# Hybrid attention decoder with top-two mixture of experts and final norm

A Trainium2 kernel in Tile, and a series of changes to it. Each change is traced through the code, then its result is given.

After the attention blocks, `moe` routes 256 tokens to two of 32 experts and walks the experts in 16 pairs. For each pair, `gather` builds one-hot tiles on the Vector engine and uses matmuls to collect up to `CAP` = 64 tokens per expert into `xe`, with gates in `gw`; the pair's matmuls then run gate, up and down, and the result is added into `ht`. Expert weights stream by DMA into raw tiles drawn in rotation from the pools listed in `self.order`, requested `ahead` entries early by `load`. `overflow` is a conditional block with a loop over all 32 experts for tokens ranked 64 or higher, after which a final norm scales `ht` and stores it. The framework derives waits from tile accesses, and a tile's slot passes on only when all accesses to the earlier tile are done.

## The inputs

The reference program's inputs, by name, type and shape:

~~~text
x: float32 [1, 256, 1024]
p: float32 [2, 1, 256, 256]
positions: int32 [1, 256]
g_ffn1: float32 [2, 1024]
g_mix: float32 [2, 1024]
g_ffn2: float32 [2, 1024]
g_ple: float32 [2, 1024]
ffn1_w_in: float32 [2, 1024, 5632]
ffn1_w_out: float32 [2, 2816, 1024]
ffn2_w_in: float32 [2, 1024, 5632]
ffn2_w_out: float32 [2, 2816, 1024]
ple_w_proj: float32 [2, 256, 1024]
ple_w_gate: float32 [2, 1024, 1024]
mla_w_in: float32 [1, 1024, 800]
mla_g_q_lat: float32 [1, 512]
mla_w_uq: float32 [1, 512, 1536]
mla_g_kv_lat: float32 [1, 256]
mla_w_ukv: float32 [1, 256, 2048]
mla_g_qn: float32 [1, 96]
mla_g_kn: float32 [1, 96]
mla_w_o: float32 [1, 1024, 1024]
fox_w_in: float32 [1, 1024, 3088]
fox_b_f: float32 [1, 16]
fox_g_qn: float32 [1, 64]
fox_g_kn: float32 [1, 64]
fox_w_o: float32 [1, 1024, 1024]
mix_norm_g_2: float32 [1, 1024]
w_in_2: float32 [1, 1024, 3592]
conv_a_w_2: float32 [1, 3, 512]
conv_a_norm_g_2: float32 [1, 512]
dn_conv_w_2: float32 [1, 4, 1536]
dn_a_log_2: float32 [1, 4]
dn_dt_bias_2: float32 [1, 4]
dn_norm_g_2: float32 [1, 128]
w_out_2: float32 [1, 1024, 1024]
ffn_norm_g_2: float32 [1, 1024]
router_group_w_2: float32 [1, 1024, 4]
router_expert_w_2: float32 [1, 1024, 32]
w_gate_2: float32 [1, 32, 1024, 512]
w_up_2: float32 [1, 32, 1024, 512]
w_down_2: float32 [1, 32, 512, 1024]
final_norm_g_2: float32 [1024]
~~~

## The kernel

This version passes the check below. Parts that the changes do not touch are left out, as marked.

~~~python
from contextlib import ExitStack
import numpy as np
import concourse.bass as bass
import concourse.tile as tile
from concourse import mybir
F32 = mybir.dt.float32
F32R = mybir.dt.float32r
BF16 = mybir.dt.bfloat16
I32 = mybir.dt.int32
AF = mybir.ActivationFunctionType
ALU = mybir.AluOpType
AX = mybir.AxisListType
PSUM = bass.MemoryType.PSUM
P = 128
T = 256
KD = 8
NFF = 22
EPS = 1e-6
CAP = 64
NWS = 4
MORE = (9, 3)
NEG = -1.0e30
_GV = [
# ... lines 24 to 28 left out
_RV = [("qrope", 32), ("krope", 32), ("bf", 16), ("dt", 4), ("alog", 4), ("invf", 16)]
_CV = [("ident", 128), ("ones", 128), ("triu", 128), ("tris", 128), ("cmask", 128),
       ("iota", CAP), ("rev", 8), ("rev4", 4)]
_C2 = [("ninf", 128), ("pinf", 128), ("lv0", 128), ("lvt", 6 * 128), ("sel", 2)]
_SW = [("kpe", 32), ("fox", 16), ("ba", 8), ("rt", 36)]
def _offs(cols):
    d, o = {}, 0
    for n, w in cols:
        d[n] = (o, w)
        o += w
    return d, o
GV, NGV = _offs(_GV)
RV, NRV = _offs(_RV)
CV, NCV = _offs(_CV)
C2, NC2 = _offs(_C2)
SW, NSW = _offs(_SW)
SHAPE = {"in": (8, 256), "out": (2, 1024), "proj": (2, 1024), "gate": (8, 256), "z": (8, 256), "uq": (4, 384),
# ... lines 46 to 74 left out
    def __init__(self, parts, nk, cols):
        self.parts, self.half, self.cols = parts, nk // 2, cols
    def _get(self, k, which):
        j = k % self.half
        return self.parts[k // self.half][which][:, j * self.cols:(j + 1) * self.cols]
    def hi(self, k):
        return self._get(k, 0)
    def lo(self, k):
        return self._get(k, 1)
class Pairs:
    def __init__(self, hi, lo):
        self.h, self.l = hi, lo
    def hi(self, k):
        return self.h[k // 2][:, k % 2]
    def lo(self, k):
        return self.l[k // 2][:, k % 2]
def bc_mid(a, n):
    return a.rearrange("p (o x) -> p o x", o=1).broadcast_to([a.shape[0], n, a.shape[1]])
def bc_last(a, n):
    return a.rearrange("p (x o) -> p x o", o=1).broadcast_to([a.shape[0], a.shape[1], n])
class Builder:
    def __init__(self, ctx, tc, ins, outs, stop=None):
# ... lines 97 to 99 left out
        self.cp = ep(tc.tile_pool(name="cp", bufs=1))
        self.pp = ep(tc.tile_pool(name="pp", bufs=1, space=PSUM))
# ... lines 102 to 106 left out
    def ring(self, n):
        pool = self.ctx.enter_context(self.tc.tile_pool(name=f"wr{len(self.rings)}", bufs=n, side="right"))
        self.rings.append((pool, n))
        self.order = [p for p, n in self.rings for _ in range(n)]
        self.at = -1
    def raw(self):
        self.at += 1
        return self.order[self.at % len(self.order)].tile([P, 2048], F32, tag="raw", name=self.nm("raw"))
    def open_dense(self):
        self.dense = ExitStack()
        ep, tc = self.dense.enter_context, self.tc
        self.xp = ep(tc.tile_pool(name="xp", bufs=1))
        self.ws = ep(tc.tile_pool(name="ws", bufs=NWS))
        self.sp = ep(tc.tile_pool(name="sp", bufs=2))
    def nm(self, s):
        self.n += 1
        return f"{s}{self.n}"
    def ps(self):
        return self.pp.tile([P, 512], F32, tag="b", name=self.nm("pb"), bufs=2)
    def psf(self):
        return self.pp.tile([P, 512], F32, tag="f", name=self.nm("pf"), bufs=2)
    def ps2(self):
        return self.pp.tile([P, 2, 512], F32, tag="a", name=self.nm("pa"), bufs=2)
    def load_consts(self):
        nc, cp = self.nc, self.cp
        self.gv = cp.tile([P, NGV], F32, name="gv")
        self.h = [cp.tile([P, 2, T], F32, name=f"h{i}") for i in range(4)]
        self.cv = cp.tile([P, NCV], F32, name="cv")
        self.rv = cp.tile([P, NRV], F32, name="rv")
        self.pos_i = cp.tile([P, 2], I32, name="pos_i")
# ... lines 137 to 144 left out
    def more_consts(self):
        nc, cp = self.nc, self.cp
        self.identb = cp.tile([P, P], BF16, name="identb")
        self.maskb = cp.tile([P, P], BF16, name="maskb")
# ... lines 149 to 153 left out
        for n, (o, wd) in SW.items():
            v = raw[:, KD * o:KD * (o + wd)].rearrange("p (k c) -> p k c", k=KD)
            if n == "rt":
                self.rw = cp.tile([P, KD, wd], F32, name="rw")
                o, w_ = GV["ffn2nd"]
                nc.vector.tensor_mul(self.rw, v, bc_last(self.gv[:, o:o + w_], wd))
            else:
                self.swhi[n] = self.xp.tile([P, KD, wd], F32R, name=f"swh_{n}")
                self.swlo[n] = self.xp.tile([P, KD, wd], F32R, name=f"swl_{n}")
                self.split(self.swhi[n], self.swlo[n], v)
    def c(self, n):
        o, w = CV[n]
        return self.cv[:, o:o + w]
    def g(self, n, i=0):
        o, w = GV[n]
        return self.gv[:, o + i:o + i + 1]
    def r(self, n):
        o, w = RV[n]
        return self.rv[:, o:o + w]
    def w(self, *key):
# ... lines 174 to 182 left out
        for s in range(2):
            hi = self.ws.tile([P, 1024], F32R, tag="whi", name=self.nm("whi"))
            lo = self.ws.tile([P, 1024], F32R, tag="wlo", name=self.nm("wlo"))
# ... lines 186 to 191 left out
    def on_pool(self, key, s):
        f, _, kind, i = key
        if kind in ("uq", "ukv"):
            return i > 0
        if kind == "qkv":
            return i > 2
        return kind == "wo" and s == 1 or f == "blk2" and kind not in ("dq", "wo") and s == 1
# ... lines 199 to 206 left out
    def tri(self, out, a, b, first, last, skip=False):
        nc = self.nc
        kw = dict(skip_group_check=skip)
        nc.tensor.matmul(out, a[0], b[0], start=first, stop=False, **kw)
        nc.tensor.matmul(out, a[0], b[1], start=False, stop=False, **kw)
        nc.tensor.matmul(out, a[1], b[0], start=False, stop=last, **kw)
    def rsqrt(self, pool, src, inv, tag, mult=None):
        nc = self.nc
        n = src.shape[1]
        t = [pool.tile([P, n], F32, tag=f"{tag}{i}", name=self.nm(tag)) for i in range(3)]
        m, r, u = t
        nc.vector.tensor_scalar(m, src, inv, EPS, ALU.mult, ALU.add)
        nc.vector.tensor_single_scalar(u.bitcast(I32), m.bitcast(I32), 1, ALU.logical_shift_right)
        nc.vector.tensor_scalar(r.bitcast(I32), u.bitcast(I32), -1, 0x5F3759DF, ALU.mult, ALU.add)
        for _ in range(3):
            nc.vector.tensor_mul(u, r, r)
            nc.vector.scalar_tensor_tensor(u, u, -0.5, m, ALU.mult, ALU.mult)
            nc.vector.scalar_tensor_tensor(r, u, 1.5, r, ALU.add, ALU.mult)
        if mult is not None:
            nc.vector.tensor_scalar(r, r, mult, None, ALU.mult)
        return r
    def tok_bc(self, out, col):
        self.nc.tensor.matmul(out, col.broadcast_to([P, P]), self.ident, start=True, stop=True)
    def xtiles(self):
        hi = [self.xp.tile([P, 2, T], F32R, tag=f"xh{i}", name=self.nm("xh")) for i in range(4)]
        lo = [self.xp.tile([P, 2, T], F32R, tag=f"xl{i}", name=self.nm("xl")) for i in range(4)]
        return Pairs(hi, lo)
    def prep(self, gname, bc=True):
        nc = self.nc
        X = self.xtiles()
        for k in range(KD):
            self.split(X.hi(k), X.lo(k), self.h[k // 2][:, k % 2], self.g(gname, k))
        acc = self.sp.tile([P, 512], F32, tag="sqa", name=self.nm("sqa"), bufs=1)
        for i in range(4):
# ... lines 241 to 244 left out
            sq = self.sp.tile([P, 512], F32, tag="sq", name=self.nm("sq"))
# ... lines 246 to 254 left out
        rB = self.sp.tile([P, T], F32, tag="rB", name=self.nm("rB"))
# ... lines 256 to 274 left out
    def ws_jobs(self, out, w, X, k0=0, cols=(0, 1), opens=True):
        jobs = []
        for n, s in enumerate(cols):
            c = slice(s * P, (s + 1) * P)
            jobs.append((out[:, n * T:(n + 1) * T], lambda k, c=c: (w.hi(k)[:, c], w.lo(k)[:, c]),
                         lambda k: (X.hi(k0 + k), X.lo(k0 + k)), opens and n == 0))
        return jobs
    def xs_job(self, out, w, X, t, c=None, k0=0, wk0=0, opens=True):
        ts = slice(t * P, (t + 1) * P)
        c = slice(None) if c is None else c
        return (out, lambda k: (X.hi(k0 + k)[:, ts], X.lo(k0 + k)[:, ts]),
                lambda k: (w.hi(wk0 + k)[:, c], w.lo(wk0 + k)[:, c]), opens)
    def small(self, n, X):
# ... lines 288 to 295 left out
        return pt[:, :2 * wd].rearrange("p (t c) -> p t c", t=2)
    def add_h(self, i, ps, scale=1.0):
        h = self.h[i].rearrange("p k t -> p (k t)")
        if scale == 1.0:
            self.nc.vector.tensor_add(h, ps, h)
        else:
            self.nc.vector.scalar_tensor_tensor(h, ps, scale, h, ALU.mult, ALU.add)
    def ffn(self, f, l):
        with self.tc.tile_pool(name="fp", bufs=2) as fp:
            self.ffn_(fp, f, l)
    def ffn_(self, fp, f, l):
# ... lines 307 to 323 left out
        for j in range(half):
# ... lines 325 to 331 left out
            tt = fp.tile([P, 4, T], F32, tag="tt", name=self.nm("tt"))
# ... lines 333 to 335 left out
            ahi = fp.tile([P, 512], F32R, tag="ahi", name=self.nm("ahi"), bufs=4)
            alo = fp.tile([P, 512], F32R, tag="alo", name=self.nm("alo"), bufs=4)
# ... lines 338 to 343 left out
    def ple_load(self, pool, l):
        raw = self.raw()
        self.nc.scalar.dma_start(raw[:, :512], self.ins["pT"][l])
        hi = pool.tile([P, 2, T], F32R, tag="phi", name=self.nm("phi"))
        lo = pool.tile([P, 2, T], F32R, tag="plo", name=self.nm("plo"))
        self.split(hi.rearrange("p k t -> p (k t)"), lo.rearrange("p k t -> p (k t)"), raw[:, :512])
        self.XP = Pairs([hi], [lo])
    def ple(self, l):
        with self.tc.tile_pool(name="fp", bufs=2) as fp:
            self.ple_(fp, l)
    def ple_(self, fp, l):
        nc = self.nc
        w = self.w("ple", l, "proj", 0)
        pps = fp.tile([P, 4, 512], F32, tag="pps", name=self.nm("pps"), bufs=1)
# ... lines 358 to 363 left out
        for i in range(4):
            o = self.psf()
            self.proj(self.ws_jobs(o, self.w("ple", l, "gate", i), X), KD, outer=i == 0)
            a = fp.tile([P, 512], F32, tag="pa", name=self.nm("pa"))
# ... lines 368 to 371 left out
    def attn_qk(self, pool, q, aug=None, scale=None):
        nc = self.nc
        kw = dict(skip_group_check=True)
        S = self.ps2()
# ... lines 376 to 388 left out
        mx = pool.tile([P, 2, 2], F32, tag="mx", name=self.nm("mx"))
        nb = pool.tile([P, 2, 2], F32, tag="nb", name=self.nm("nb"))
        rs = pool.tile([P, 2, 2], F32, tag="rs", name=self.nm("rs"))
# ... lines 392 to 398 left out
        p = pool.tile([P, 2, 3 * P], F32, tag="pr", name=self.nm("pr"))
# ... lines 400 to 408 left out
    def attn_pv(self, pool, p, v, o):
        nc = self.nc
        pT = pool.tile([P, 2, 3 * P], F32, tag="pT", name=self.nm("pT"))
# ... lines 412 to 439 left out
    def wo(self, key, X, hf, dh):
        w = self.w(key, 0, "wo", 2 * hf + dh)
        for i in range(2):
            o = self.psf()
            self.proj(self.ws_jobs(o, w, X, k0=4 * hf, cols=(2 * i, 2 * i + 1)), 4)
            self.add_h(2 * dh + i, o)
    def rope(self, pool, x, nh):
        nc = self.nc
        t = [pool.tile([P, 2, nh, 16], F32, tag=f"ro{nh}_{i}", name=self.nm("ro")) for i in range(4)]
# ... lines 449 to 456 left out
    def angles(self):
        nc, cp = self.nc, self.cp
        posf = cp.tile([P, 2], F32, name="posf")
        nc.vector.tensor_copy(posf, self.pos_i)
        ang = cp.tile([P, 2, 16], F32, name="ang")
# ... lines 462 to 471 left out
        for nme, shift in (("sin", 0.0), ("cos", 0.25)):
            k = cp.tile([P, 2, 16], F32, name=f"k_{nme}")
            y = cp.tile([P, 2, 16], F32, name=f"y_{nme}")
# ... lines 475 to 487 left out
    def mla(self):
        nc, tc = self.nc, self.tc
        with tc.tile_pool(name="mla", bufs=2) as mp, tc.tile_pool(name="mla1", bufs=1) as m1:
# ... lines 491 to 496 left out
            C = Pairs([m1.tile([P, 2, T], F32R, name=f"czh{i}") for i in range(3)],
                      [m1.tile([P, 2, T], F32R, name=f"czl{i}") for i in range(3)])
            sq = mp.tile([P, 6, T], F32, tag="big", name=self.nm("sqz"), bufs=1)
# ... lines 500 to 505 left out
            rl = m1.tile([P, 4], F32, name="rl")
            kpe = m1.tile([P, 2, 1, 32], F32, name="kpe")
            sp1 = m1.tile([P, 2], F32, name="sp1")
            def latent_norms():
# ... lines 510 to 518 left out
                r2 = m1.tile([P, 2], F32, name="r2")
                ms = m1.tile([P, 4], F32, name="ms")
# ... lines 521 to 525 left out
            def shared_key():
                for t in range(2):
                    nc.scalar.activation(kpe[:, t, 0], pk[:, t], AF.Copy, scale=rT[:, t:t + 1])
                    s3 = mp.tile([P, 32], F32, tag="s3", name=self.nm("s3"))
                    nc.scalar.activation(s3, kpe[:, t, 0], AF.Square, accum_out=sp1[:, t:t + 1])
                nc.vector.tensor_mul(kpe[:, :, 0], kpe[:, :, 0], bc_mid(self.r("krope"), 2))
                self.rope(m1, kpe, 1)
            O = self.xtiles()
            G = {}
            wkv = {}
            def proj_q(g):
# ... lines 537 to 539 left out
                q = mp.tile([P, 2, 4, 96], F32, tag="q", name=self.nm("q"), bufs=3)
# ... lines 541 to 548 left out
            def proj_kv(g):
                k_ = mp.tile([P, 2, 4, 96], F32, tag="k", name=self.nm("k"), bufs=3)
                v = mp.tile([P, 2, 256], F32, tag="v", name=self.nm("v"), bufs=3)
# ... lines 552 to 558 left out
            def norms(g):
                q, k_, _ = G[g]
                sq = mp.tile([P, 6, T], F32, tag="big", name=self.nm("sqh"), bufs=1).rearrange("p a b -> p (a b)")
                sq1 = sq[:, 0:768].rearrange("p (t h d) -> p t h d", t=2, h=4)
                sq2 = sq[:, 768:1280].rearrange("p (t h d) -> p t h d", t=2, h=4)
                ss = mp.tile([P, 2, 2, 4], F32, tag="ss", name=self.nm("ss"))
# ... lines 565 to 571 left out
                rq = mp.tile([P, 2, 4], F32, tag="rq", name=self.nm("rq"), bufs=3)
# ... lines 573 to 580 left out
            def trans(g):
                tr = []
                for src, gn in ((G[g][0], "mlaq"), (G[g][1], "mlak")):
                    d = mp.tile([96, 4, T], F32, tag=gn + "T", name=self.nm(gn))
# ... lines 585 to 597 left out
            def qk(p):
                g, jj = p // 2, p % 2
                tr = G[g][4]
                return self.attn_qk(mp, [(tr[0][:, 2 * jj + j], tr[1][:, 2 * jj + j]) for j in range(2)],
                                    scale=G[g][3][:, :, 2 * jj:2 * jj + 2])
            def pv(p, pr):
                v, jj = G[p // 2][2], p % 2
                self.attn_pv(mp, pr, lambda j, t: v[:, t, (2 * jj + j) * 64:(2 * jj + j + 1) * 64], (O.hi(p), O.lo(p)))
# ... lines 606 to 623 left out
    def fox(self):
        nc, tc = self.nc, self.tc
        with tc.tile_pool(name="fox", bufs=2) as mp, tc.tile_pool(name="fox1", bufs=1) as m1, \
                tc.tile_pool(name="foxd", bufs=1, space=bass.MemoryType.DRAM) as dp:
            X, _, rT = self.prep("mix_1", bc=False)
            cd = dp.tile([4, 16, T], F32, name="cd")
            aug = m1.tile([P, 2, 4, T], F32R, name="aug")
            nc.gpsimd.memset(aug.bitcast(F32), 1.0)
            def decay():
                pf = self.small("fox", X)
                f = m1.tile([P, 2, 16], F32, name="ff")
                fa = m1.tile([P, 2, 16], F32, name="ffa")
# ... lines 636 to 645 left out
                rows = [m1.tile([16, T], F32R, name=n) for n in ("chi", "clo", "nhi", "nlo")]
# ... lines 647 to 655 left out
            O = Pairs([m1.tile([P, 2, T], F32R, name=f"foh{i}") for i in range(4)],
                      [m1.tile([P, 2, T], F32R, name=f"fol{i}") for i in range(4)])
            G = {}
            def group(g):
                G[g] = {"qk": mp.tile([P, 2, 2, 4, 64], F32, tag="qk", name=self.nm("qk"), bufs=3),
                        "v": mp.tile([P, 2, 256], F32, tag="v", name=self.nm("v"), bufs=3)}
            def job(g, n):
                o = self.ps2()[:, 0] if g + n == 0 else self.psf()
                w = self.w("fox", 0, "qkv", 3 * g + n)
                return o, [self.xs_job(o[:, t * T:(t + 1) * T], w, X, t, opens=t == 0) for t in range(2)]
            def evac(g, n, o):
                for t in range(2):
                    dst = G[g]["v"][:, t] if n == 2 else G[g]["qk"][:, n, t].rearrange("p h d -> p (h d)")
                    nc.scalar.activation(dst, o[:, t * T:(t + 1) * T], AF.Copy, scale=rT[:, t:t + 1])
            def project(g, n, outer=False):
                if g not in G:
                    group(g)
                o, j = job(g, n)
                self.proj(j, KD, outer)
                evac(g, n, o)
            def norms(g):
                sq = mp.tile([P, 16, 64], F32, tag="big", name=self.nm("sqh"))
                q16 = G[g]["qk"].rearrange("p a t h d -> p (a t h) d")
                ss = mp.tile([P, 16], F32, tag="ss", name=self.nm("ss"))
# ... lines 680 to 684 left out
            def trans(g):
                tr = []
                for n, gn in ((0, "foxq"), (1, "foxk")):
                    d = mp.tile([P, 2, T], F32, tag=gn + "T", name=self.nm(gn))
# ... lines 689 to 700 left out
            def qk(p):
                g, jj = p // 2, p % 2
                tr = G[g]["tr"]
                rows = slice(32 * g, 32 * g + 4)
                return self.attn_qk(mp, [(tr[0][j * 64:(j + 1) * 64, jj], tr[1][j * 64:(j + 1) * 64, jj]) for j in range(2)],
                                    aug=lambda j: (aug[rows, 0, 2 * jj + j], aug[rows, 1, 2 * jj + j]))
            def pv(p, pr):
                v, jj = G[p // 2]["v"], p % 2
                self.attn_pv(mp, pr, lambda j, t: v[:, t, (2 * jj + j) * 64:(2 * jj + j + 1) * 64], (O.hi(p), O.lo(p)))
# ... lines 710 to 733 left out
    def blk2(self):
        nc, tc = self.nc, self.tc
        Y = None
        with tc.tile_pool(name="b2", bufs=2) as mp, tc.tile_pool(name="b21", bufs=1) as m1:
            c2 = m1.tile([P, NC2], F32, name="c2")
            nc.scalar.dma_start(c2, self.ins["c2"])
            cc = {n: c2[:, o:o + w_] for n, (o, w_) in C2.items()}
            X, rB, rT = self.prep("mix2")
            PAD = 3
            def h4(a):
                return a.rearrange("p (h k) -> p h k", h=4)
            def m512(n):
                return m1.tile([P, 512], F32, tag=n, name=n)
            def sm(n, w_=8):
                return m1.tile([P, w_], F32, name=n)
            def project(n, evac, outer=False):
                for i in range(2):
                    o = self.psf()
                    self.proj(self.ws_jobs(o, self.w("blk2", 0, n, i), X), KD, outer=outer and i == 0)
                    evac(i, o.rearrange("p (s t) -> p s t", s=2))
            def scaled(n, dst, outer=False):
                project(n, lambda i, o: nc.vector.tensor_mul(dst[:, 2 * i:2 * i + 2], o, bc_mid(rB, 2)), outer)
            def t4(a):
                return a.rearrange("p i (s t) -> p (i s) t", s=2)
            def padded(n, outer=False):
                cb = mp.tile([P, 4, PAD + T], F32, tag="cb", name=self.nm("cb"))
                nc.vector.memset(cb[:, :, 0:PAD], 0.0)
                scaled(n, cb[:, :, PAD:], outer)
                return cb
            def conv(y, cb, gname, k, first, stride):
                off = PAD + 1 - k
                for f in range(4):
                    nc.scalar.activation(y[:, f], cb[:, f, off:off + T], AF.Copy, scale=self.g(gname, first + f))
                    for j in range(1, k):
                        nc.vector.scalar_tensor_tensor(y[:, f], cb[:, f, off + j:off + j + T],
                                                       self.g(gname, stride * j + first + f), y[:, f], ALU.mult, ALU.add)
            def norm_cols(y, sel, ncol, inv, mult=None):
                pt = self.ps()
                for f in range(4):
                    for t in range(2):
                        c = (f * 2 + t) * ncol
                        nc.tensor.matmul(pt[:, c:c + ncol], y[:, f, t * P:(t + 1) * P], sel, start=True, stop=True)
                return self.rsqrt(mp, pt[:, :8 * ncol], inv, f"nc{ncol}", mult)
            def norm_bc(r):
                pb = self.ps2()
                pf = pb.rearrange("p i t -> p (i t)")
                for c in range(8):
                    self.tok_bc(pf[:, c * P:(c + 1) * P], r[:, c:c + 1])
                return t4(pb)
            def sq4():
                return m1.tile([P, 4, T], F32, tag="sq4", name=self.nm("sq4"))
            def front(ti, n, outer=False):
                cb = padded(n, outer)
                y = m1.tile([P, 4, T], F32, tag=n, name=n)
# ... lines 788 to 791 left out
                sq = sq4()
                nc.scalar.activation(sq, y, AF.Square)
                return y, sq
            def normed(y, sq, mult):
                r = norm_cols(sq, self.ones[:, :1], 1, 1.0, mult)
                nc.vector.tensor_mul(y, y, norm_bc(r))
            qT, sqq = front(0, "dq", True)
            pb = self.small("ba", X)
            beta, al, ab, ea = sm("beta"), sm("al"), sm("ab"), sm("ea", 4)
            for t in range(2):
                ts = slice(4 * t, 4 * t + 4)
                nc.vector.tensor_scalar(beta[:, ts], pb[:, t, 0:4], rT[:, t:t + 1], None, ALU.mult)
                nc.vector.scalar_tensor_tensor(al[:, ts], pb[:, t, 4:8], rT[:, t:t + 1], self.r("dt"), ALU.mult, ALU.add)
            normed(qT, sqq, 128.0 ** -0.5)
            kT, sqk = front(1, "dk")
            nc.vector.scalar_tensor_tensor(ab, al, -1.0, al, ALU.mult, ALU.max)
            nc.scalar.activation(ab, ab, AF.Exp, scale=-1.0)
            nc.scalar.activation(beta, beta, AF.Exp, scale=-1.0)
            nc.scalar.activation(ea, self.r("alog"), AF.Exp)
            nc.scalar.activation(ab, ab, AF.Ln, bias=1.0)
            nc.vector.tensor_scalar(beta, beta, 1.0, None, ALU.add)
            nc.vector.reciprocal(beta, beta)
            nc.vector.scalar_tensor_tensor(al, al, 0.0, ab, ALU.max, ALU.add)
            nc.vector.scalar_tensor_tensor(al.rearrange("p (t h) -> p t h", t=2), al.rearrange("p (t h) -> p t h", t=2),
                                           -1.0, bc_mid(ea, 2), ALU.mult, ALU.mult)
            pg = self.ps()
            nc.tensor.matmul(pg[:, :8], self.c("triu"), al, start=True, stop=True)
            gc, eg, kd = sm("gc"), sm("eg", 4), sm("kd", 4)
            nc.vector.tensor_copy(gc, pg[:, :8])
            normed(kT, sqk, None)
            dec, decT = [m512("dec0"), m512("dec1")], [m512("decT0"), m512("decT1")]
            egb = m512("egb")
            for t in range(2):
                G = self.ps()
# ... lines 826 to 838 left out
            for t in range(2):
                nc.scalar.activation(decT[t], decT[t], AF.Exp)
                nc.scalar.activation(dec[t], dec[t], AF.Exp, scale=-1.0)
            inT, XX = decT, [m1.tile([P, 2, 512], F32, name=f"XX{t}") for t in range(2)]
            L = dec
# ... lines 844 to 858 left out
            for t in range(2):
                l0 = mp.tile([P, 512], F32, tag="P2", name=self.nm("l0"))
# ... lines 861 to 866 left out
            for l in range(1, 7):
                for t in range(2):
# ... lines 869 to 872 left out
                    P2 = mp.tile([P, 512], F32, tag="P2", name=self.nm("P2"))
# ... lines 874 to 885 left out
            XT = [XX[t][:, 1] for t in range(2)]
# ... lines 887 to 898 left out
            nc.vector.tensor_mul(h4(qd), qT[:, :, P:T], h4(egb))
            be = sm("be", 4)
            nc.vector.tensor_mul(be, beta[:, 4:8], eg)
            def per_head(f):
# ... lines 903 to 908 left out
            vn0, S1 = [m1.tile([P, 512], F32, tag=f"dec{i}", name=n) for i, n in enumerate(("vn0", "S1"))]
            r1 = m1.tile([P, 512], F32, tag="egb", name="r1")
            vn1 = m1.tile([P, 512], F32, tag="kdec", name="vn1")
# ... lines 912 to 917 left out
            ah = m1.tile([P, 4, T], F32, name="ah")
# ... lines 919 to 921 left out
            ya = m1.tile([P, 4, T], F32, name="ya")
# ... lines 923 to 925 left out
            sz = m1.tile([P, 4, T], F32, tag="dq", name="sz")
            scaled("dz", sz)
            nc.scalar.activation(sz, sz, AF.Silu)
            sq = sq4()
            nc.scalar.activation(sq, ya, AF.Square)
            r = norm_cols(sq, cc["sel"], 2, 1.0 / 64)
            ex = m1.tile([P, 16, 64], F32, tag="sq4", name="ex")
# ... lines 933 to 939 left out
            Y = self.xtiles()
            for k in range(4):
                self.split(Y.hi(k), Y.lo(k), ya[:, k], self.g("convag", k))
            yb = m1.tile([P, 4, T], F32, tag="dv", name="yb")
            sq = sq4()
            for i in range(2):
# ... lines 946 to 954 left out
                pv = po.rearrange("p (s t) -> p s t", s=2)
                nc.scalar.activation(sq[:, 2 * i:2 * i + 2], pv, AF.Square)
                nc.vector.tensor_mul(yb[:, 2 * i:2 * i + 2], pv, sz[:, 2 * i:2 * i + 2])
            r = norm_cols(sq, self.ones[:, :1], 1, 1.0 / 128)
# ... lines 959 to 964 left out
    def moe(self):
        nc, tc = self.nc, self.tc
        with tc.tile_pool(name="moe", bufs=2) as mp, tc.tile_pool(name="moe1", bufs=1) as m1:
            def sm(shape, n):
                return m1.tile(shape, F32, name=n)
            gb = self.raw()
            nc.scalar.dma_start(gb[:, :1024], self.ins["gb"][:, 0:1024])
            self.ring(MORE[1])
            pl = self.ps2()[:, 0, 0:72].rearrange("p (t c) -> p t c", t=2)
# ... lines 974 to 978 left out
            for hf in range(2):
                for t in range(2):
# ... lines 981 to 984 left out
                    pts.append((t, hf, pt))
            ht = {}
            hg = m1.tile([P, 2, 1024], F32, name="hg")
            ssh = sm([P, 2, 2], "ssh")
            for t, hf, pt in pts:
                d = ht[t, hf] = self.h[2 * t + hf].rearrange("p k t -> p (k t)")
                nc.scalar.copy(d, pt)
            lg = sm([P, 2, 36], "lg")
            nc.vector.tensor_copy(lg, pl)
            def bl(a, n):
                return a.rearrange("p (t o) -> p t o", o=1).broadcast_to(list(a.shape) + [n])
# ... lines 996 to 998 left out
            def first_max(src, n, rev, pre):
                m, oh, mi = sm([P, 2], pre + "m"), sm([P, 2, n], pre + "oh"), sm([P, 2], pre + "mi")
                nc.vector.tensor_reduce(m, src, AX.X, ALU.max)
                nc.vector.tensor_tensor(oh, src, bl(m, n), ALU.is_equal)
# ... lines 1003 to 1007 left out
            gob = goh.rearrange("p t (g o) -> p t g o", o=1).broadcast_to([P, 2, 4, 8])
            sel, el = sm([P, 2, 4, 8], "sel"), sm([P, 2, 8], "el")
            nc.vector.tensor_mul(sel, el4, gob)
            nc.vector.tensor_reduce(el, sel.rearrange("p t g e -> p t e g"), AX.X, ALU.add)
            m1_, oh1 = first_max(el, 8, rev8, "e1")
            e2 = sm([P, 2, 8], "e2")
            nc.vector.scalar_tensor_tensor(e2, oh1, NEG, el, ALU.mult, ALU.add)
            m2_, oh2 = first_max(e2, 8, rev8, "e2")
            me, M = sm([P, 2, 8], "me"), sm([P, 2, 4, 8], "M")
            nc.vector.tensor_add(me, oh1, oh2)
            def eb(a):
                return a.rearrange("p t (o e) -> p t o e", o=1).broadcast_to([P, 2, 4, 8])
# ... lines 1020 to 1024 left out
            nc.tensor.matmul(pr[:, 32:64], self.c("tris"), Mf[:, 1], start=False, stop=True)
            rk = sm([P, 2, 32], "rk")
            nc.vector.scalar_tensor_tensor(rk, pr[:, :64].rearrange("p (t e) -> p t e", t=2), 1.0, Mf, ALU.add, ALU.mult)
            nc.vector.tensor_scalar(rk, rk, -1.0, None, ALU.add)
            for t, hf, _ in pts:
                nc.vector.tensor_mul(hg[:, t, hf * 512:(hf + 1) * 512], ht[t, hf], gb[:, hf * 512:(hf + 1) * 512])
            for t, hf, _ in pts:
                sq = mp.tile([P, 512], F32, tag="ea", name=self.nm("msq"))
                nc.scalar.activation(sq, ht[t, hf], AF.Square, accum_out=ssh[:, t, hf:hf + 1])
            ms = sm([P, 2], "ms")
            nc.vector.tensor_add(ms, ssh[:, :, 0], ssh[:, :, 1])
            rT = self.rsqrt(m1, ms, 1.0 / 1024, "mrT")
            ge, gp = sm([P, 2, 4], "ge"), sm([P, 2], "gp")
            nc.vector.tensor_sub(ge, gl, bl(gm, 4))
            x2, g1, g2 = sm([P, 2], "x2"), sm([P, 2], "g1"), sm([P, 2], "g2")
            nc.vector.tensor_sub(x2, m2_, m1_)
            nc.vector.tensor_mul(x2, x2, rT)
            nc.scalar.activation(x2, x2, AF.Exp)
            for t in range(2):
                nc.scalar.activation(ge[:, t], ge[:, t], AF.Exp, scale=rT[:, t:t + 1], accum_out=gp[:, t:t + 1])
            nc.vector.scalar_tensor_tensor(g1, x2, 1.0, gp, ALU.add, ALU.mult)
            nc.vector.reciprocal(g1, g1)
            nc.vector.tensor_mul(g2, g1, x2)
            ga, GA = sm([P, 2, 8], "ga"), sm([P, 2, 4, 8], "GA")
            nc.vector.tensor_mul(oh1, oh1, bl(g1, 8))
            nc.vector.tensor_mul(oh2, oh2, bl(g2, 8))
            nc.vector.tensor_add(ga, oh1, oh2)
            nc.vector.tensor_mul(GA, gob, eb(ga))
            GAf = GA.rearrange("p t g e -> p t (g e)")
            mx, m0, mi = sm([P, 1], "ovm"), sm([1, 1], "ovs"), m1.tile([1, 1], I32, name="ovi")
            nc.vector.tensor_reduce(mx, rk.rearrange("p t e -> p (t e)"), AX.X, ALU.max)
            pt = self.ps()
            nc.tensor.transpose(pt[:1, :P], mx, self.ident)
            nc.vector.tensor_reduce(m0, pt[:1, :P], AX.X, ALU.max)
            nc.vector.tensor_copy(mi, m0)
            top = nc.values_load(mi[0:1, 0:1], min_val=-1, max_val=T)
            iota = self.c("iota")
            loads, cur = [(e, kk) for pr_ in range(16) for kk in range(6) for e in (2 * pr_, 2 * pr_ + 1)], {}
            ahead = len(self.order) - 4
            def load(i):
                while len(cur) < min(len(loads), i + ahead):
                    e, kk = loads[len(cur)]
                    raw = self.raw()
                    nc.sync.dma_start(raw, self.ins["eall"][e * 6 + kk])
                    cur[len(cur)] = raw
                return cur[i]
            def gather(p):
                oh = mp.tile([P, 2, 2 * CAP], F32, tag="oh", name=self.nm("oh"))
                og = mp.tile([P, 2, 2 * CAP], F32, tag="og", name=self.nm("og"))
                for t in range(2):
                    for e in range(2):
                        c, sl = slice(2 * p + e, 2 * p + e + 1), slice(e * CAP, (e + 1) * CAP)
                        nc.vector.tensor_scalar(oh[:, t, sl], iota, rk[:, t, c], rT[:, t:t + 1], ALU.is_equal, ALU.mult)
                        nc.vector.tensor_scalar(og[:, t, sl], iota, rk[:, t, c], GAf[:, t, c], ALU.is_equal, ALU.mult)
                xe = mp.tile([P, KD, 2 * CAP], F32, tag="xe", name=self.nm("xe"))
                for hf in range(2):
                    px = (self.ps, self.psf)[hf]()
                    for k in range(4):
                        for t in range(2):
                            nc.tensor.matmul(px[:, k * P:(k + 1) * P], hg[:, t, (4 * hf + k) * P:(4 * hf + k + 1) * P],
                                             oh[:, t], start=t == 0, stop=t == 1)
                    d = xe[:, 4 * hf:4 * hf + 4].rearrange("p k s -> p (k s)")
                    if hf == 0:
                        nc.scalar.copy(d, px)
                    else:
                        nc.vector.tensor_copy(d, px)
                pw = self.ps()
                for t in range(2):
                    nc.tensor.transpose(pw[:, t * P:(t + 1) * P], og[:, t], self.ident)
                gw = mp.tile([P, T], F32, tag="gw", name=self.nm("gw"))
                nc.vector.tensor_copy(gw, pw[:, :T])
                return xe, gw
            def halves(i, e, s, q):
                return cur[i + e][:, s * 1024 + q * 512:s * 1024 + (q + 1) * 512]
            nxt = gather(0)
            for p in range(16):
                xe, gw = nxt
                c0 = 12 * p
                pgu = self.ps2()
                for kk in range(4):
                    load(c0 + 2 * kk + 1)
                    for s in range(2):
                        k = 2 * kk + s
                        for q in range(2):
                            for e in range(2):
                                nc.tensor.matmul(pgu[e * 64:(e + 1) * 64, q], xe[:, k, e * CAP:(e + 1) * CAP],
                                                 halves(c0 + 2 * kk, e, s, q), start=k == 0, stop=k == KD - 1)
                a = mp.tile([P, 512], F32, tag="ea", name=self.nm("ea"))
                nc.scalar.activation(a, pgu[:, 0], AF.Silu)
                nc.vector.tensor_mul(a, a, pgu[:, 1])
                if p < 15:
                    nxt = gather(p + 1)
                pt = self.psf()
                for k in range(4):
                    nc.tensor.transpose(pt[:, k * P:(k + 1) * P], a[:, k * P:(k + 1) * P], self.ident)
                aT = mp.tile([P, 512], F32, tag="eaT", name=self.nm("eaT"))
                nc.vector.tensor_copy(aT, pt)
                py = self.ps2()
                for kk in range(2):
                    load(c0 + 8 + 2 * kk + 1)
                    for s in range(2):
                        k = 2 * kk + s
                        for q in range(2):
                            for e in range(2):
                                nc.tensor.matmul(py[e * 64:(e + 1) * 64, q], aT[:, k * P + e * 64:k * P + (e + 1) * 64],
                                                 halves(c0 + 8 + 2 * kk, e, s, q), start=k == 0, stop=k == 3)
                for q in range(2):
                    y = mp.tile([P, 512], F32, tag="ey", name=self.nm("ey"))
                    nc.scalar.copy(y, py[:, q])
                    for t in range(2):
                        pc = (self.ps, self.psf)[t]()
                        nc.tensor.matmul(pc, gw[:, t * P:(t + 1) * P], y, start=True, stop=True)
                        nc.vector.tensor_add(ht[t, q], pc, ht[t, q])
            self.overflow(top, m1, mp, rk, GAf, hg, rT, ht)
            fg = self.raw()
            nc.sync.dma_start(fg[:, :1024], self.ins["gb"][:, 1024:2048])
            sf = sm([P, 2, 2], "sf")
            og = [[mp.tile([P, 512], F32, tag=n, name=self.nm("fo")) for n in ("ey", "eaT")] for _ in range(2)]
            for q in range(2):
                for t in range(2):
                    sq = mp.tile([P, 512], F32, tag="ea", name=self.nm("fsq"))
                    nc.scalar.activation(sq, ht[t, q], AF.Square, accum_out=sf[:, t, q:q + 1])
            for t in range(2):
                nc.gpsimd.tensor_tensor(og[t][1], ht[t, 1], fg[:, 512:1024], ALU.mult)
            ms = sm([P, 2], "fms")
            nc.vector.tensor_add(ms, sf[:, :, 0], sf[:, :, 1])
            r = self.rsqrt(m1, ms, 1.0 / 1024, "frT")
            for t in range(2):
                nc.vector.scalar_tensor_tensor(og[t][0], ht[t, 0], r[:, t:t + 1], fg[:, 0:512], ALU.mult, ALU.mult)
                nc.scalar.activation(og[t][1], og[t][1], AF.Copy, scale=r[:, t:t + 1])
                for q in range(2):
                    (nc.sync, nc.scalar)[q].dma_start(self.outs["out"][t * P:(t + 1) * P, q * 512:(q + 1) * 512], og[t][q])
    def overflow(self, top, m1, mp, rk, GAf, hg, rT, ht):
        nc, tc = self.nc, self.tc
        with tc.If(top >= CAP):
            ov = m1.tile([P, 2, 32], F32, name="ovg")
            nc.vector.tensor_scalar(ov, rk, float(CAP), None, ALU.is_ge)
            nc.vector.tensor_mul(ov, ov, GAf)
            hT = []
            for t in range(2):
                x = mp.tile([P, KD, P], F32, tag="xe", name=self.nm("ohT"))
                for hf in range(2):
                    hn = mp.tile([P, 512], F32, tag="ea", name=self.nm("ohn"))
                    nc.vector.tensor_scalar(hn, hg[:, t, hf * 512:(hf + 1) * 512], rT[:, t:t + 1], None, ALU.mult)
                    pt = self.ps()
                    for k in range(4):
                        nc.tensor.transpose(pt[:, k * P:(k + 1) * P], hn[:, k * P:(k + 1) * P], self.ident)
                    nc.vector.tensor_copy(x[:, 4 * hf:4 * hf + 4].rearrange("p k t -> p (k t)"), pt)
                hT.append(x)
            with tc.For_i(0, 32, 1) as e:
                def load(kk):
                    raw = self.raw()
                    nc.sync.dma_start(raw.rearrange("p (o c) -> p o c", o=1),
                                      self.ins["eall"][bass.ds(e * 6 + kk, 1)].rearrange("o p c -> p o c"))
                    return raw
                pgu = [self.ps2() for _ in range(2)]
                for kk in range(4):
                    raw = load(kk)
                    for s in range(2):
                        k = 2 * kk + s
                        for t in range(2):
                            for q in range(2):
                                nc.tensor.matmul(pgu[t][:, q], hT[t][:, k],
                                                 raw[:, s * 1024 + q * 512:s * 1024 + (q + 1) * 512],
                                                 start=k == 0, stop=k == KD - 1)
                aT = []
                for t in range(2):
                    a = mp.tile([P, 512], F32, tag="ea", name=self.nm("oa"))
                    nc.scalar.activation(a, pgu[t][:, 0], AF.Silu)
                    nc.vector.tensor_mul(a, a, pgu[t][:, 1])
                    pt = self.ps()
                    for k in range(4):
                        nc.tensor.transpose(pt[:, k * P:(k + 1) * P], a[:, k * P:(k + 1) * P], self.ident)
                    b = mp.tile([P, 512], F32, tag="eaT", name=self.nm("oaT"))
                    nc.vector.tensor_copy(b, pt)
                    aT.append(b)
                py = [self.ps2() for _ in range(2)]
                for kk in range(2):
                    raw = load(4 + kk)
                    for s in range(2):
                        k = 2 * kk + s
                        for t in range(2):
                            for q in range(2):
                                nc.tensor.matmul(py[t][:, q], aT[t][:, k * P:(k + 1) * P],
                                                 raw[:, s * 1024 + q * 512:s * 1024 + (q + 1) * 512],
                                                 start=k == 0, stop=k == 3)
                for t in range(2):
                    for q in range(2):
                        d = ht[t, q]
                        nc.vector.scalar_tensor_tensor(d, py[t][:, q], ov[:, t, bass.ds(e, 1)], d, ALU.mult, ALU.add)
    def run(self):
# ... lines 1216 to 1218 left out
        def stage(name, fn, *a):
            fn(*a)
            if self.stop == name:
                for i in range(4):
                    nc.sync.dma_start(self.outs["dbg"][:, 2 * i:2 * i + 2], self.h[i])
                self.dense.close()
                return True
            return False
        for l in range(2):
# ... lines 1228 to 1234 left out
            with self.tc.tile_pool(name="ph", bufs=1) as ph:
# ... lines 1236 to 1244 left out
def _f(a):
    return np.asarray(a)
def _kt(w):
    k, n = w.shape
    return w.reshape(k // P, P, n).transpose(1, 0, 2)
def pack(I):
    A = {}
# ... lines 1252 to 1258 left out
    def col(v):
        return v.reshape(-1, P).T
    gq, gk = _f(I["mla_g_qn"])[0], _f(I["mla_g_kn"])[0]
    one = np.ones(64, np.float32)
    gv = {"qlat": col(_f(I["mla_g_q_lat"])[0]), "kvlat": col(_f(I["mla_g_kv_lat"])[0]),
          "mlaq": cat([gq[:64], one])[:, None], "mlak": cat([gk[:64], one])[:, None],
          "foxq": np.tile(_f(I["fox_g_qn"])[0], 2)[:, None], "foxk": np.tile(_f(I["fox_g_kn"])[0], 2)[:, None],
# ... lines 1266 to 1277 left out
    rv = {"qrope": gq[64:], "krope": gk[64:], "bf": _f(I["fox_b_f"])[0], "dt": _f(I["dn_dt_bias_2"])[0],
          "alog": _f(I["dn_a_log_2"])[0], "invf": invf}
    A["gb"] = np.ascontiguousarray(np.broadcast_to(cat([_f(I["ffn_norm_g_2"])[0], _f(I["final_norm_g_2"])])[None], (P, 2048)))
    A["rv"] = np.ascontiguousarray(np.broadcast_to(cat([rv[n] for n, _ in _RV])[None], (P, NRV)))
    i = np.arange(P)
# ... lines 1283 to 1300 left out
    plan = stream_plan()
    wall = np.empty((len(plan), P, 2048), np.float32)
    for n, (f, l, kind, i) in enumerate(plan):
        if kind == "in":
# ... lines 1305 to 1343 left out
def kernel(**inputs):
# ... lines 1345 to 1348 left out
    ins = {n: nc.dram_tensor(f"in_{n}", a.shape, mybir.dt.from_np(a.dtype), kind="ExternalInput").ap()
           for n, a in arrays.items()}
    outs = {"out": nc.dram_tensor("out_0", (T, 1024), F32, kind="ExternalOutput").ap()}
    with tile.TileContext(nc) as tc:
        with ExitStack() as ctx:
            Builder(ctx, tc, ins, outs).run()
    r = run_bass_kernel_spmd(nc, [{f"in_{n}": a for n, a in arrays.items()}], core_ids=[0])
    return r.results[0]["out_0"].reshape(1, T, 1024)
~~~

## The check

Each version is built for the chip and then run in the instruction-level simulator with its race detector on. The run must end, and the outputs must be finite and agree with the reference within bounds. A version can fail by a data race (a PSUM bank conflict among them), a semaphore race, a deadlock, NaN or inf, wrong values, a read of memory that it has not written, or a refusal by the build. The simulator fills memory that was never written with NaN and refuses most reads of bytes that still belong to an earlier tile. Tile gives a tile its slot at its first write; tiles of one tag take their slots in the order in which the code first writes them, while other ready work may be reordered; a deadlock over slots is found when the kernel is built.

## Change 1, to the kernel above

This one passes the check and is taken as given; some later changes start from it.

~~~diff
--- before.py
+++ after.py
@@ -1096,10 +1096,18 @@
                 return xe, gw
             def halves(i, e, s, q):
                 return cur[i + e][:, s * 1024 + q * 512:s * 1024 + (q + 1) * 512]
+            fg = hg.rearrange("p t d -> p (t d)")
+            sf = sm([P, 2, 2], "sf")
             nxt = gather(0)
             for p in range(16):
+                c0 = 12 * p
+                if p == 15:
+                    load(c0)
+                    assert len(cur) == len(loads) and len(self.order) >= 18
+                    self.overflow(top, m1, mp, rk, GAf, hg, rT, ht)
+                    nxt = gather(p)
+                    nc.scalar.dma_start(fg[:, 0:1024], self.ins["gb"][:, 1024:2048])
                 xe, gw = nxt
-                c0 = 12 * p
                 pgu = self.ps2()
                 for kk in range(4):
                     load(c0 + 2 * kk + 1)
@@ -1112,7 +1120,7 @@
                 a = mp.tile([P, 512], F32, tag="ea", name=self.nm("ea"))
                 nc.scalar.activation(a, pgu[:, 0], AF.Silu)
                 nc.vector.tensor_mul(a, a, pgu[:, 1])
-                if p < 15:
+                if p < 14:
                     nxt = gather(p + 1)
                 pt = self.psf()
                 for k in range(4):
@@ -1135,25 +1143,19 @@
                         pc = (self.ps, self.psf)[t]()
                         nc.tensor.matmul(pc, gw[:, t * P:(t + 1) * P], y, start=True, stop=True)
                         nc.vector.tensor_add(ht[t, q], pc, ht[t, q])
-            self.overflow(top, m1, mp, rk, GAf, hg, rT, ht)
-            fg = self.raw()
-            nc.sync.dma_start(fg[:, :1024], self.ins["gb"][:, 1024:2048])
-            sf = sm([P, 2, 2], "sf")
-            og = [[mp.tile([P, 512], F32, tag=n, name=self.nm("fo")) for n in ("ey", "eaT")] for _ in range(2)]
-            for q in range(2):
-                for t in range(2):
-                    sq = mp.tile([P, 512], F32, tag="ea", name=self.nm("fsq"))
-                    nc.scalar.activation(sq, ht[t, q], AF.Square, accum_out=sf[:, t, q:q + 1])
-            for t in range(2):
-                nc.gpsimd.tensor_tensor(og[t][1], ht[t, 1], fg[:, 512:1024], ALU.mult)
+                        if p == 15:
+                            sq = mp.tile([P, 512], F32, tag="ea", name=self.nm("fsq"))
+                            nc.scalar.activation(sq, ht[t, q], AF.Square, accum_out=sf[:, t, q:q + 1])
+                            if q == 1:
+                                nc.gpsimd.tensor_tensor(ht[t, 1], ht[t, 1], fg[:, 512:1024], ALU.mult)
             ms = sm([P, 2], "fms")
             nc.vector.tensor_add(ms, sf[:, :, 0], sf[:, :, 1])
             r = self.rsqrt(m1, ms, 1.0 / 1024, "frT")
             for t in range(2):
-                nc.vector.scalar_tensor_tensor(og[t][0], ht[t, 0], r[:, t:t + 1], fg[:, 0:512], ALU.mult, ALU.mult)
-                nc.scalar.activation(og[t][1], og[t][1], AF.Copy, scale=r[:, t:t + 1])
+                nc.vector.scalar_tensor_tensor(ht[t, 0], ht[t, 0], r[:, t:t + 1], fg[:, 0:512], ALU.mult, ALU.mult)
+                nc.scalar.activation(ht[t, 1], ht[t, 1], AF.Copy, scale=r[:, t:t + 1])
                 for q in range(2):
-                    (nc.sync, nc.scalar)[q].dma_start(self.outs["out"][t * P:(t + 1) * P, q * 512:(q + 1) * 512], og[t][q])
+                    (nc.sync, nc.scalar)[q].dma_start(self.outs["out"][t * P:(t + 1) * P, q * 512:(q + 1) * 512], ht[t, q])
     def overflow(self, top, m1, mp, rk, GAf, hg, rT, ht):
         nc, tc = self.nc, self.tc
         with tc.If(top >= CAP):
~~~

## Change 2, on top of change 1

~~~diff
--- before.py
+++ after.py
@@ -1060,7 +1060,7 @@
             top = nc.values_load(mi[0:1, 0:1], min_val=-1, max_val=T)
             iota = self.c("iota")
             loads, cur = [(e, kk) for pr_ in range(16) for kk in range(6) for e in (2 * pr_, 2 * pr_ + 1)], {}
-            ahead = len(self.order) - 4
+            ahead = 14
             def load(i):
                 while len(cur) < min(len(loads), i + ahead):
                     e, kk = loads[len(cur)]
@@ -1120,7 +1120,7 @@
                 a = mp.tile([P, 512], F32, tag="ea", name=self.nm("ea"))
                 nc.scalar.activation(a, pgu[:, 0], AF.Silu)
                 nc.vector.tensor_mul(a, a, pgu[:, 1])
-                if p < 14:
+                if p < 15:
                     nxt = gather(p + 1)
                 pt = self.psf()
                 for k in range(4):
~~~

The change fixes `ahead` at 14 and lets pair 14 also call `gather(15)`, which is called again after `overflow`. Two things are to be checked: whether both `xe` slots can be released to `hT` after the earlier `gather(15)`, and whether `load(c0)` at the last pair has requested all of `loads` without `overflow` displacing unread raw tiles.

Pair 14 now calls `gather(15)`, and that `xe` is written by `nc.scalar.copy(d, px)` and `nc.vector.tensor_copy(d, px)`. No matmul reads it, because `nxt = gather(p)` at `p == 15` replaces the tuple before `xe, gw = nxt` unpacks it. Its slot is released once the two copies are done. The other slot belongs to pair 14's `xe`, whose matmuls are written before `overflow`. Both slots of tag `xe` come free for `hT`, and the second `gather(15)` takes one after the block. The unread `gw` is released in the same way, by its one copy.

Pair 14's last request is `load(179)`, which fills `cur` to min(192, 193) = 192. `load(c0)` asks for min(192, 194) and draws nothing, so `len(cur) == len(loads)` holds. Tiles 180 to 191 are unread and `overflow` draws six, 18 consecutive draws in a rotation asserted to hold at least 18. Each pool is asked for no more tiles than its slots, so no unread weight is displaced.

Verdict: it passes the check.

Result: the version passed the check.

## Change 3, on top of change 2

~~~diff
--- before.py
+++ after.py
@@ -1100,14 +1100,13 @@
             sf = sm([P, 2, 2], "sf")
             nxt = gather(0)
             for p in range(16):
+                xe, gw = nxt
                 c0 = 12 * p
                 if p == 15:
                     load(c0)
                     assert len(cur) == len(loads) and len(self.order) >= 18
                     self.overflow(top, m1, mp, rk, GAf, hg, rT, ht)
-                    nxt = gather(p)
                     nc.scalar.dma_start(fg[:, 0:1024], self.ins["gb"][:, 1024:2048])
-                xe, gw = nxt
                 pgu = self.ps2()
                 for kk in range(4):
                     load(c0 + 2 * kk + 1)
~~~

The change drops the `gather(p)` after `overflow` and takes `xe, gw` from `nxt` at the top of each iteration. Two things are to be checked: whether the two `hT` tiles of tag `xe` can get slots while the last pair's `xe` awaits its matmuls, and whether the load into `fg` follows every read of `hg`.

Tag `xe` has two slots, since pool `mp` is opened with `bufs=2`. Pair 14 calls `gather(15)`, and pair 15 unpacks that tile at the top of its iteration. Its readers are pair 15's gate and up matmuls, written after the `overflow` call, so it holds one slot when the block is reached. The block writes two `hT` tiles of tag `xe`, and both stay live through the loop over experts. One slot is free and two are needed.

The circle closes over PSUM. The held slot is released by pair 15's matmuls. They write a `pgu` from `self.ps2()`, tag `a`, and the block's own `pgu` and `py` tiles of that tag come earlier in the code and are first written earlier. The matmuls therefore wait for the block, the block waits for `xe`, and `xe` waits for the matmuls. The condition's value at run time does not matter, because slots are assigned at build.

The load into `fg` stands after every read of `hg`, but the schedule never reaches it.

Verdict: it deadlocks.

Result: the version deadlocked.

~~~text
DeadlockException: Deadlock detected!
Tile ohT2248_16450 (needed by I-16446, BassTileConditionalBlock from kernel.py::1160) is waiting for a slot of tag 'xe' of pool 'moe' (bufs=2); only 1 of that tag's slots is held (by xe2231_16374), but this control-flow block can't start until as many are free as its body uses.
If the tiles on a line above must be live at the same time, raise bufs= for their tag or give some of them another tag.
  line 1353, in kernel: with tile.TileContext(nc) as tc:
~~~

## Change 4, to the kernel above

~~~diff
--- before.py
+++ after.py
@@ -1060,7 +1060,7 @@
             top = nc.values_load(mi[0:1, 0:1], min_val=-1, max_val=T)
             iota = self.c("iota")
             loads, cur = [(e, kk) for pr_ in range(16) for kk in range(6) for e in (2 * pr_, 2 * pr_ + 1)], {}
-            ahead = len(self.order) - 4
+            ahead = 14
             def load(i):
                 while len(cur) < min(len(loads), i + ahead):
                     e, kk = loads[len(cur)]
~~~

The change sets the weight prefetch distance `ahead` to the constant 14 instead of `len(self.order) - 4`. Two things are to be checked: whether the raw tiles requested and not yet read always fit in the slots of `self.order`, and whether `load` has put every entry into `cur` before `halves` reads it.

For `i = c0 + 2 * kk + 1`, `load(i)` requests entries through `i + 13`, and the matmuls that follow read entries `i - 1` and `i`. At most 15 requested tiles are unread at that point. `self.order` repeats in a cycle and lists each pool as often as it has slots, so, with the weights' last reads coming in the order of the draws, the tile whose slot a new draw inherits was drawn one full rotation earlier, or before the first request of `load`. Were all slots taken, the new DMA would wait for matmuls on that older weight. Those matmuls need no weight beyond the one drawn right after that older one, and the rotation holds at least the three slots of `self.ring(MORE[1])`, so they need only weights drawn before the waiting one. The wait ends, and no unread tile is overwritten.

`halves` reads `cur[i + e]` with its own `i` equal to `c0 + 2 * kk` or `c0 + 8 + 2 * kk`, so the highest index is the one just passed to `load`. The loop leaves `len(cur)` at no less than min(192, `i` + 14). For the last index, 191, that is 192, and every lookup finds its entry. The total stays 192 draws, so `overflow` and `fg` start from the same place in the rotation.

Verdict: it passes the check.

Result: the version passed the check.

## Change 5, to the kernel above

~~~diff
--- before.py
+++ after.py
@@ -1112,7 +1112,7 @@
                 a = mp.tile([P, 512], F32, tag="ea", name=self.nm("ea"))
                 nc.scalar.activation(a, pgu[:, 0], AF.Silu)
                 nc.vector.tensor_mul(a, a, pgu[:, 1])
-                if p < 15:
+                if p < 14:
                     nxt = gather(p + 1)
                 pt = self.psf()
                 for k in range(4):
~~~

The change lowers the bound on the in-loop `gather(p + 1)` call from `p < 15` to `p < 14`. Two things are to be checked: whether `nxt` holds the tokens and gates of experts 30 and 31 when the last pair unpacks it, and whether the `xe` and `gw` slots read there still belong to the tiles being read.

`gather(0)` stands before the loop, and with `if p < 14:` the in-loop calls are `gather(1)` to `gather(14)`. Pair 14 makes no call, so `nxt` still holds the tuple of `gather(14)` when pair 15 executes `xe, gw = nxt`. In `gather` the column is `2 * p + e`, so this `xe` holds the tokens of experts 28 and 29, and this `gw` their gates. Pair 15 reads weights from `c0` = 180 on, which `loads` assigns to experts 30 and 31. Tokens routed to 28 and 29 therefore get a second addition from the wrong experts' weights, and tokens routed to 30 and 31 lose that term.

The slots raise no alarm. No later `gather` writes tag `xe` or `gw`, and the `hT` tiles of `overflow` are written after pair 15's matmuls. The second reading of both tiles finds their own, fully written bytes, so there is no NaN and no refused read.

`nc.vector.tensor_add(ht[t, q], pc, ht[t, q])` puts the wrong sums into `ht`, and the final norm carries them to the output.

Verdict: it gives wrong values.

Result: the version gave wrong values.

~~~text
output 0 (1, 256, 1024): relative error 2.493e-01 (under 2e-2 is asked for); farthest at (0, 212, 613): -0.7100468277931213 for 3.1132848262786865
~~~

## Change 6, on top of change 1

~~~diff
--- before.py
+++ after.py
@@ -1060,7 +1060,7 @@
             top = nc.values_load(mi[0:1, 0:1], min_val=-1, max_val=T)
             iota = self.c("iota")
             loads, cur = [(e, kk) for pr_ in range(16) for kk in range(6) for e in (2 * pr_, 2 * pr_ + 1)], {}
-            ahead = len(self.order) - 4
+            ahead = 14
             def load(i):
                 while len(cur) < min(len(loads), i + ahead):
                     e, kk = loads[len(cur)]
~~~

The change replaces the prefetch distance `len(self.order) - 4` with the constant 14, leaving the early `overflow` call where it is. Two things are to be checked: whether `load(c0)` at the last pair fills `cur` with all of `loads`, and whether the raw slots hold the unread weight tiles together with the six that `overflow` requests.

The last call in pair 14 is `load(179)`, whose bound is min(192, 179 + 14) = 192. At `p == 15` the call `load(c0)` has `i` = 180 and bound min(192, 194) = 192. `cur` then holds all 16 × 6 × 2 = 192 entries, and the later `load` calls of pair 15 draw nothing.

Pair 14's matmuls, which read tiles 168 to 179, stand before the `overflow` call. Unread there are tiles 180 to 191, the twelve newest draws. The body of `overflow` calls its own `load` four times and then twice, six draws in all. The `assert` puts `len(self.order)` at 18 or more, and the rotation lists each pool once per slot. Twelve plus six consecutive draws thus ask each pool for at most its own number of slots, and the block finds its six without touching a weight.

Tag `xe` also suffices: pair 14 does not call `gather(15)`, its own matmuls on `xe` precede the block, and `gather(p)` follows it. `hT` gets both slots, and pair 15 unpacks the fresh `gather(15)`.

Verdict: it passes the check.

Result: the version passed the check.

## Change 7, to the kernel above

~~~diff
--- before.py
+++ after.py
@@ -1150,10 +1150,10 @@
             nc.vector.tensor_add(ms, sf[:, :, 0], sf[:, :, 1])
             r = self.rsqrt(m1, ms, 1.0 / 1024, "frT")
             for t in range(2):
-                nc.vector.scalar_tensor_tensor(og[t][0], ht[t, 0], r[:, t:t + 1], fg[:, 0:512], ALU.mult, ALU.mult)
-                nc.scalar.activation(og[t][1], og[t][1], AF.Copy, scale=r[:, t:t + 1])
+                nc.vector.scalar_tensor_tensor(ht[t, 0], ht[t, 0], r[:, t:t + 1], fg[:, 0:512], ALU.mult, ALU.mult)
+                nc.scalar.activation(ht[t, 1], ht[t, 1], AF.Copy, scale=r[:, t:t + 1])
                 for q in range(2):
-                    (nc.sync, nc.scalar)[q].dma_start(self.outs["out"][t * P:(t + 1) * P, q * 512:(q + 1) * 512], og[t][q])
+                    (nc.sync, nc.scalar)[q].dma_start(self.outs["out"][t * P:(t + 1) * P, q * 512:(q + 1) * 512], ht[t, q])
     def overflow(self, top, m1, mp, rk, GAf, hg, rT, ht):
         nc, tc = self.nc, self.tc
         with tc.If(top >= CAP):
~~~

The change makes the final scaling read and write `ht` in place and sends the output DMAs from `ht` instead of `og`. Two things are to be checked: whether `ht[t, 1]` carries the gain `fg[:, 512:1024]` when it is scaled by `r`, and whether the in-place writes to `ht` follow every read of its earlier values.

The gain for columns 512 to 1023 is applied in one place, `nc.gpsimd.tensor_tensor(og[t][1], ht[t, 1], fg[:, 512:1024], ALU.mult)`. It reads `ht[t, 1]` and writes the product to `og[t][1]`; `ht[t, 1]` itself is unchanged. The new scaling line is `nc.scalar.activation(ht[t, 1], ht[t, 1], AF.Copy, scale=r[:, t:t + 1])`, which multiplies the ungained values by `r` alone. The DMA then stores `ht[t, 1]`, and nothing reads `og[t][1]`. Half of every output row leaves without `final_norm_g_2`, which `pack` places in `gb` columns 1024 to 2047. The other half is right, because its `scalar_tensor_tensor` multiplies by both `r` and `fg[:, 0:512]`.

The in-place writes are ordered. The squares into `sf` and the `nc.gpsimd.tensor_tensor` read `ht` in earlier lines, and the writes to the same tiles wait for those reads. The squares also feed `ms` and hence `r`. No stale or half-written value reaches the DMA, so the output is finite, and columns 512 to 1023 are off by the missing gain.

Verdict: it gives wrong values.

Result: the version gave wrong values.

~~~text
output 0 (1, 256, 1024): relative error 3.440e-02 (under 2e-2 is asked for); farthest at (0, 209, 872): 3.221510171890259 for 2.7093818187713623
~~~

## Change 8, on top of change 6

~~~diff
--- before.py
+++ after.py
@@ -1100,14 +1100,13 @@
             sf = sm([P, 2, 2], "sf")
             nxt = gather(0)
             for p in range(16):
+                xe, gw = nxt
                 c0 = 12 * p
                 if p == 15:
                     load(c0)
                     assert len(cur) == len(loads) and len(self.order) >= 18
                     self.overflow(top, m1, mp, rk, GAf, hg, rT, ht)
-                    nxt = gather(p)
                     nc.scalar.dma_start(fg[:, 0:1024], self.ins["gb"][:, 1024:2048])
-                xe, gw = nxt
                 pgu = self.ps2()
                 for kk in range(4):
                     load(c0 + 2 * kk + 1)
~~~

The change removes the `gather(p)` call after `overflow` and unpacks `nxt` at the top of each iteration. Two things are to be checked: whether `nxt` holds the result of `gather(15)` when the last pair unpacks it, and whether `hT` can take both `xe` slots while the unpacked `xe` still has matmuls to feed.

The in-loop call is guarded by `if p < 14:`, so the last tuple assigned to `nxt` comes from `gather(14)`. With `nxt = gather(p)` gone, pair 15 unpacks that tuple again. This alone would feed the tokens and gates of experts 28 and 29 to the weights of experts 30 and 31, a fault of values that shows only in a run. The second place stops the build before that.

Pool `mp` gives tag `xe` two slots. The `xe` of `gather(14)` is read by pair 14 and, after the `overflow` call, by pair 15's gate and up matmuls, so it still holds one slot at the block. `overflow` writes two `hT` tiles of that tag and keeps both through its loop, and one slot is free. The held slot waits for pair 15's matmuls. Those write a `pgu` of PSUM tag `a`, which comes after the block's own `pgu` and `py` in that tag's order. The block waits for the slot, the slot for the matmuls, and the matmuls for the block.

Verdict: it deadlocks.

Result: the version deadlocked.

~~~text
DeadlockException: Deadlock detected!
Tile ohT2241_16414 (needed by I-16410, BassTileConditionalBlock from kernel.py::1160) is waiting for a slot of tag 'xe' of pool 'moe' (bufs=2); only 1 of that tag's slots is held (by xe2201_16238), but this control-flow block can't start until as many are free as its body uses.
If the tiles on a line above must be live at the same time, raise bufs= for their tag or give some of them another tag.
  line 1353, in kernel: with tile.TileContext(nc) as tc:
~~~
